# Reworked final-tile statistics for the RMS norms: weighted matmul for the last channel tile, earlier squares, split PSUM sums

A Trainium2 kernel in Tile, reviewed for correctness before it was run.

## The reference

~~~python
import math
import jax, jax.numpy as jnp
from jax import lax
import numpy as np
D_MODEL = 2048
BATCH = 1
SEQ = 256
DEPTH = 2
GRID_W = 64
CTX_LEN = 256
N_MIXERS = 2
MIXER_S5 = 0
MIXER_POOL = 1
S5_GROUP = 16
S5_GROUPS = D_MODEL // S5_GROUP
S5_STATE = 64
S5_DT_MIN = 0.001
S5_DT_MAX = 0.1
POOL_WINDOWS = (2, 4, 8, 16)
POOL_GROUPS = len(POOL_WINDOWS)
POOL_CH = D_MODEL // POOL_GROUPS
D_FF = ((8 * D_MODEL // 3 + 255) // 256) * 256
N_MOD = 6
RMS_EPS = 1e-6
POS_BASE = 10000.0
N_S5_LAYERS = (DEPTH + 1) // 2
N_POOL_LAYERS = DEPTH // 2
kernel_name = "hybrid_s5_pool_convffn_dit"
def _rmsnorm(x, g):
    xf = x.astype(jnp.float32)
    y = xf * lax.rsqrt(jnp.mean(xf * xf, axis=-1, keepdims=True) + RMS_EPS)
    return (y * g.astype(jnp.float32)).astype(x.dtype)
def _modulate(xn, shift, scale):
    return xn * (1 + scale) + shift
def _grid_pos_emb(n_tokens, dim):
    rows = n_tokens // GRID_W
    r, col = jnp.meshgrid(jnp.arange(rows, dtype=jnp.float32),
                          jnp.arange(GRID_W, dtype=jnp.float32), indexing="ij")
    quarter = dim // 4
    omega = 1.0 / (POS_BASE ** (jnp.arange(quarter, dtype=jnp.float32) / quarter))
    def enc(p):
        ang = p.reshape(-1, 1) * omega[None, :]
        return jnp.concatenate([jnp.sin(ang), jnp.cos(ang)], axis=-1)
    return jnp.concatenate([enc(r), enc(col)], axis=-1)
def _ssm_combine(e1, e2):
    a1r, a1i, b1r, b1i = e1
    a2r, a2i, b2r, b2i = e2
    return (a2r * a1r - a2i * a1i,
            a2r * a1i + a2i * a1r,
            a2r * b1r - a2i * b1i + b2r,
            a2r * b1i + a2i * b1r + b2i)
def _s5_discretize(lam_re, lam_im, log_step, b_re, b_im):
    f32 = jnp.float32
    lam_re, lam_im = lam_re.astype(f32), lam_im.astype(f32)
    b_re, b_im = b_re.astype(f32), b_im.astype(f32)
    dt = jnp.exp(log_step.astype(f32))[:, None]
    mag = jnp.exp(lam_re * dt)
    abar_re = mag * jnp.cos(lam_im * dt)
    abar_im = mag * jnp.sin(lam_im * dt)
    nr, ni = abar_re - 1.0, abar_im
    den = lam_re * lam_re + lam_im * lam_im
    fr = (nr * lam_re + ni * lam_im) / den
    fi = (ni * lam_re - nr * lam_im) / den
    bbar_re = fr[..., None] * b_re - fi[..., None] * b_im
    bbar_im = fr[..., None] * b_im + fi[..., None] * b_re
    return abar_re, abar_im, bbar_re, bbar_im
def _s5_states(u_g, abar_re, abar_im, bbar_re, bbar_im, reverse, h0=None):
    b_re = jnp.einsum("blgc,gpc->blgp", u_g, bbar_re)
    b_im = jnp.einsum("blgc,gpc->blgp", u_g, bbar_im)
    if h0 is not None:
        h0_re, h0_im = h0
        first = -1 if reverse else 0
        b_re = b_re.at[:, first].add(abar_re * h0_re - abar_im * h0_im)
        b_im = b_im.at[:, first].add(abar_re * h0_im + abar_im * h0_re)
    a_re = jnp.broadcast_to(abar_re, b_re.shape)
    a_im = jnp.broadcast_to(abar_im, b_im.shape)
    _, _, h_re, h_im = lax.associative_scan(_ssm_combine, (a_re, a_im, b_re, b_im),
                                            reverse=reverse, axis=1)
    return h_re, h_im
def _s5_readout(h_re, h_im, c_re, c_im):
    return (jnp.einsum("blgp,gcp->blgc", h_re, c_re.astype(jnp.float32))
            - jnp.einsum("blgp,gcp->blgc", h_im, c_im.astype(jnp.float32)))
def _s5_glu(y, glu_w, dtype):
    z = jax.nn.gelu(y).astype(dtype)
    val, gate = jnp.split(z @ glu_w, 2, axis=-1)
    return val * jax.nn.sigmoid(gate)
def _s5_mixer(u, u_c, lam_re, lam_im, log_step, b_re, b_im, c_re, c_im, d_skip, glu_w,
              with_ctx_out):
    bsz, n_lat, dim = u.shape
    n_ctx = u_c.shape[1]
    u_g = u.astype(jnp.float32).reshape(bsz, n_lat, S5_GROUPS, S5_GROUP)
    uc_g = u_c.astype(jnp.float32).reshape(bsz, n_ctx, S5_GROUPS, S5_GROUP)
    dsk = d_skip.astype(jnp.float32).reshape(S5_GROUPS, S5_GROUP)
    y = u_g * dsk
    y_c = uc_g * dsk if with_ctx_out else None
    for direction, rev in ((0, False), (1, True)):
        disc = _s5_discretize(lam_re[direction], lam_im[direction], log_step[direction],
                              b_re[direction], b_im[direction])
        hc_re, hc_im = _s5_states(uc_g, *disc, reverse=rev)
        end = 0 if rev else -1
        h_re, h_im = _s5_states(u_g, *disc, reverse=rev, h0=(hc_re[:, end], hc_im[:, end]))
        y = y + _s5_readout(h_re, h_im, c_re[direction], c_im[direction])
        if with_ctx_out:
            y_c = y_c + _s5_readout(hc_re, hc_im, c_re[direction], c_im[direction])
    out = _s5_glu(y.reshape(bsz, n_lat, dim), glu_w, u.dtype)
    out_c = _s5_glu(y_c.reshape(bsz, n_ctx, dim), glu_w, u.dtype) if with_ctx_out else None
    return out, out_c
def _pool_mixer(u, w, scale):
    bsz, n_tok, dim = u.shape
    uf = u.astype(jnp.float32)
    csum = jnp.concatenate([jnp.zeros((bsz, 1, dim), jnp.float32),
                            jnp.cumsum(uf, axis=1)], axis=1)
    t = jnp.arange(n_tok)
    groups = []
    for g, win in enumerate(POOL_WINDOWS):
        lo = jnp.clip(t - win // 2, 0, n_tok - 1)
        hi = jnp.clip(t + win // 2 - 1, 0, n_tok - 1)
        ch = slice(g * POOL_CH, (g + 1) * POOL_CH)
        cs = csum[:, :, ch]
        cnt = (hi - lo + 1).astype(jnp.float32)[None, :, None]
        groups.append((cs[:, hi + 1] - cs[:, lo]) / cnt - uf[:, :, ch])
    p = jnp.stack(groups, axis=2).astype(u.dtype)
    y = jnp.einsum("blgc,gcd->blgd", p, w).reshape(bsz, n_tok, dim)
    return y * scale
def _conv_ffn(u, up, conv, conv_b, down):
    h = u @ up
    hp = jnp.pad(h, ((0, 0), (1, 1), (0, 0)))
    h = hp[:, :-2] * conv[0] + hp[:, 1:-1] * conv[1] + hp[:, 2:] * conv[2] + conv_b
    val, gate = jnp.split(h, 2, axis=-1)
    return (jax.nn.silu(gate) * val) @ down
def setup_inputs(seed: int = 0) -> dict:
    key = jax.random.key(seed)
    ks = jax.random.split(key, 24)
    f32 = jnp.float32
    nrm = lambda k, shp: jax.random.normal(k, shp, f32)
    G, P, C = S5_GROUPS, S5_STATE, S5_GROUP
    s5_lam_re = -0.5 + 0.01 * nrm(ks[5], (N_S5_LAYERS, 2, G, P))
    s5_lam_im = math.pi * jnp.arange(P, dtype=f32) + 0.01 * nrm(ks[6], (N_S5_LAYERS, 2, G, P))
    s5_log_step = jax.random.uniform(ks[7], (N_S5_LAYERS, 2, G), f32,
                                     math.log(S5_DT_MIN), math.log(S5_DT_MAX))
    ffn_conv = 0.3 * nrm(ks[18], (DEPTH, 3, 2 * D_FF))
    ffn_conv = ffn_conv.at[:, 1].add(1.0)
    return {
        "x": nrm(ks[0], (BATCH, SEQ, D_MODEL)),
        "c": nrm(ks[1], (BATCH, D_MODEL)),
        "ctx": nrm(ks[2], (BATCH, CTX_LEN, D_MODEL)),
        "c_ctx": nrm(ks[3], (D_MODEL,)),
        "ada_w": 0.5 * D_MODEL ** -0.5 * nrm(ks[4], (DEPTH, D_MODEL, N_MOD * D_MODEL)),
        "ada_b": 0.01 * nrm(ks[8], (DEPTH, N_MOD * D_MODEL)),
        "norm_g": 1.0 + 0.05 * nrm(ks[9], (DEPTH, 4, D_MODEL)),
        "s5_lam_re": s5_lam_re,
        "s5_lam_im": s5_lam_im,
        "s5_log_step": s5_log_step,
        "s5_b_re": (2 * C) ** -0.5 * nrm(ks[10], (N_S5_LAYERS, 2, G, P, C)),
        "s5_b_im": (2 * C) ** -0.5 * nrm(ks[11], (N_S5_LAYERS, 2, G, P, C)),
        "s5_c_re": P ** -0.5 * nrm(ks[12], (N_S5_LAYERS, 2, G, C, P)),
        "s5_c_im": P ** -0.5 * nrm(ks[13], (N_S5_LAYERS, 2, G, C, P)),
        "s5_d": nrm(ks[14], (N_S5_LAYERS, D_MODEL)),
        "s5_glu_w": D_MODEL ** -0.5 * nrm(ks[15], (N_S5_LAYERS, D_MODEL, 2 * D_MODEL)),
        "pool_w": POOL_CH ** -0.5 * nrm(ks[16], (N_POOL_LAYERS, POOL_GROUPS, POOL_CH, POOL_CH)),
        "pool_scale": 1.0 + 0.1 * nrm(ks[17], (N_POOL_LAYERS, D_MODEL)),
        "ffn_up": D_MODEL ** -0.5 * nrm(ks[19], (DEPTH, D_MODEL, 2 * D_FF)),
        "ffn_conv": ffn_conv,
        "ffn_conv_b": 0.01 * nrm(ks[20], (DEPTH, 2 * D_FF)),
        "ffn_down": D_FF ** -0.5 * nrm(ks[21], (DEPTH, D_FF, D_MODEL)),
    }
def reference(x, c, ctx, c_ctx, ada_w, ada_b, norm_g, s5_lam_re, s5_lam_im, s5_log_step,
              s5_b_re, s5_b_im, s5_c_re, s5_c_im, s5_d, s5_glu_w, pool_w, pool_scale,
              ffn_up, ffn_conv, ffn_conv_b, ffn_down):
    n_lat = x.shape[1]
    x = x + _grid_pos_emb(n_lat, D_MODEL).astype(x.dtype)[None]
    cond = jax.nn.silu(c)
    cond_ctx = jax.nn.silu(c_ctx)
    h_ctx = ctx
    for i in range(DEPTH):
        kind = i % N_MIXERS
        k = i // N_MIXERS
        ctx_read = kind == MIXER_S5
        ctx_later = any(j % N_MIXERS == MIXER_S5 for j in range(i + 1, DEPTH))
        mod = jnp.split((cond @ ada_w[i] + ada_b[i])[:, None, :], N_MOD, axis=-1)
        u = _modulate(_rmsnorm(x, norm_g[i, 0]), mod[0], mod[1])
        if ctx_read or ctx_later:
            mod_c = jnp.split(cond_ctx @ ada_w[i] + ada_b[i], N_MOD)
            u_c = _modulate(_rmsnorm(h_ctx, norm_g[i, 0]), mod_c[0], mod_c[1])
        if kind == MIXER_S5:
            y, y_c = _s5_mixer(u, u_c, s5_lam_re[k], s5_lam_im[k], s5_log_step[k],
                               s5_b_re[k], s5_b_im[k], s5_c_re[k], s5_c_im[k],
                               s5_d[k], s5_glu_w[k], ctx_later)
        else:
            y = _pool_mixer(u, pool_w[k], pool_scale[k])
            y_c = _pool_mixer(u_c, pool_w[k], pool_scale[k]) if ctx_later else None
        x = x + mod[2] * _rmsnorm(y, norm_g[i, 1])
        f = _conv_ffn(_modulate(_rmsnorm(x, norm_g[i, 2]), mod[3], mod[4]),
                      ffn_up[i], ffn_conv[i], ffn_conv_b[i], ffn_down[i])
        x = x + mod[5] * _rmsnorm(f, norm_g[i, 3])
        if ctx_later:
            h_ctx = h_ctx + mod_c[2] * _rmsnorm(y_c, norm_g[i, 1])
            fc = _conv_ffn(_modulate(_rmsnorm(h_ctx, norm_g[i, 2]), mod_c[3], mod_c[4]),
                           ffn_up[i], ffn_conv[i], ffn_conv_b[i], ffn_down[i])
            h_ctx = h_ctx + mod_c[5] * _rmsnorm(fc, norm_g[i, 3])
    return x
_drawn_inputs = setup_inputs
def setup_inputs(seed=0):
    import zlib
    import numpy as np
    out = dict(_drawn_inputs(seed))
    spreads = {}
    factors = {'ctx': 33.248,
     'c_ctx': 36.995,
     'ada_b': 3.257,
     's5_lam_re': 64.0,
     'ffn_conv_b': 8.0,
     's5_lam_im': 3.144,
     's5_log_step': 4.293,
     's5_b_re': 4.318,
     's5_b_im': 4.399,
     's5_c_re': 4.35,
     's5_c_im': 4.344}
    for name, (base, spread) in spreads.items():
        noise = np.random.default_rng([zlib.crc32(name.encode()), seed]).standard_normal(out[name].shape)
        drawn = base * np.exp(spread * noise) if base else spread * noise
        out[name] = __import__('jax').numpy.asarray(drawn.astype(out[name].dtype))
    for name, factor in factors.items():
        out[name] = (out[name] * factor).astype(out[name].dtype)
    return out
~~~

## The kernel before

This version passed the check below.

Parts that the change does not touch are left out, as marked.

~~~python
import concourse.bass as bass
from concourse import mybir
F16 = mybir.dt.float16
F32 = mybir.dt.float32
I32 = mybir.dt.int32
AF = mybir.ActivationFunctionType
OP = mybir.AluOpType
PSUM = bass.MemoryType.PSUM
DRAM = bass.MemoryType.DRAM
P = 128
NT = 16
SEQ = 256
NG = 128
HG = 64
NFF = 44
WS = 128.0
EPS = 1e-6
MAGIC = 12582912.0
C_ID, C_BO, C_ON, C_MK, C_SEL, C_E = 0, 128, 256, 384, 400, 408
C_N = C_E + 1024
Q_AB, Q_NG, Q_CB, Q_PS, Q_D, Q_C = 0, 192, 320, 496, 512, 528
Q_N = Q_C + 32
ORDER = """
# ... lines 24 to 37 left out
class Net:
# ... lines 39 to 48 left out
    def ts(self, out, a, s1, op0, s2=None, op1=None):
        if op1 is None:
            self.nc.vector.tensor_scalar(out, a, s1, None, op0)
        else:
            self.nc.vector.tensor_scalar(out, a, s1, s2, op0, op1)
    def stt(self, out, a, s, b, op0, op1):
        self.nc.vector.scalar_tensor_tensor(out, a, s, b, op0, op1)
    def act(self, out, a, f, scale=1.0, bias=0.0):
        if isinstance(bias, float) and bias == 0.0:
            self.nc.scalar.activation(out, a, f, scale=scale)
        else:
            self.nc.scalar.activation(out, a, f, bias=bias, scale=scale)
    def copy(self, out, a, scale=1.0):
        self.act(out, a, AF.Copy, scale)
    def mm(self, out, l, r, start, stop):
        self.nc.tensor.matmul(out, l, r, start=start, stop=stop)
    def rsqrt(self, y, a, t):
# ... lines 66 to 171 left out
    PART = (
# ... lines 173 to 186 left out
    def feed1(self):
# ... lines 188 to 197 left out
        if k0 == 0:
            self.gv = self.mst.tile([P, nq], F32, tag="sm", name=f"gv{part}")
# ... lines 200 to 210 left out
    def finish(self):
# ... lines 212 to 218 left out
        rows = self.small.tile([P, nq], F32, tag="rows", name=f"rows{i}")
        self.copy(rows, self.gv)
        pc = self.mst.tile([P, nb, 8], F32, tag="bc", name=f"gc{i}")
# ... lines 222 to 225 left out
        pv = self.small.tile([P, 2, 4, nb], F32, tag="pcs", name=f"pcs{i}")
# ... lines 227 to 286 left out
    def glu0(self):
        self.pg0 = [self.mst.tile([P, SEQ], F32, tag=tg, name=f"pg0_{tg}") for tg in ("sm", "bc")]
        self.half_pair(self.pg0, 0)
    def run(self):
# ... lines 291 to 295 left out
        with tc.tile_pool(name="const", bufs=1) as cp, tc.tile_pool(name="mst", bufs=1, space=PSUM) as self.mst, tc.manual_schedule():
            self.con = cp.tile([P, C_E], F32, name="con")
            self.par = cp.tile([P, Q_N], F32, name="par")
            self.cpad = cp.tile([P, NT, 32], F32, name="cpad")
            self.mod = cp.tile([P, 12, 2, NT], F32, name="mod")
            self.Z = cp.tile([P, 4096], F32, name="Z")
            self.st = [cp.tile([P, 2048], F32, name=f"st{i}") for i in range(4)]
            self.G = cp.tile([P, 12288], F32, name="G")
            self.XW = cp.tile([P, 8192], F32, name="XW")
            self.X, self.WL = self.XW[:, 0:4096], self.XW[:, 4096:8192]
            self.Y = cp.tile([P, 4160], F32, name="Y")
            self.WH = cp.tile([P, 4096], F32, name="WH")
# ... lines 308 to 313 left out
            sg = cp.tile([P, NT, 2], F32, name="sg")
# ... lines 315 to 322 left out
    def s5(self):
        tc, nc, A = self.tc, self.nc, self.A
        con, par = self.con, self.par
        with tc.tile_pool(name="s5c", bufs=1) as cp, tc.tile_pool(name="tb", bufs=2) as tb, tc.tile_pool(
            name="small", bufs=1
        ) as self.small, tc.tile_pool(name="s5y", bufs=1, space=PSUM) as pp, tc.tile_pool(name="s5tr", bufs=2, space=PSUM) as ptr:
# ... lines 329 to 331 left out
            Z = [self.Z[:, i * 2048 : (i + 1) * 2048] for i in range(2)]
            U = self.Y.rearrange("p (g k) -> p g k", k=64)
            Bb = self.WH[:, 0:3072].rearrange("p (v x) -> p v x", v=3)
            TA = self.WH[:, 3072:4032].rearrange("p (k v g) -> p k v g", k=5, v=3)
            QX = cp.tile([P, 3, 8, HG], F32, name="QX")
            QY = self.st[3][:, 0:1536].rearrange("p (v s g) -> p v s g", v=3, s=8)
            QO = cp.tile([P, 3, 8, HG], F32, name="QO")
            ab = cp.tile([P, 2, NG], F32, name="ab")
            fr = cp.tile([P, 3, NG], F32, name="fr")
            rst = cp.tile([P, 2, 32], F32, name="rst")
            ck = cp.tile([P, 4, HG], F32, name="ck")
            gsc = cp.tile([P, 4, 4], F32, name="gsc")
# ... lines 344 to 361 left out
            def stats(x, v):
                st = ptr.tile([P, 16, 32], F32, tag="tr", name=f"st{v}")
# ... lines 364 to 369 left out
            def stats2(sts):
                a = self.small.tile([P, 2, 32], F32, name="ra")
                t = self.small.tile([P, 2, 32], F32, name="rt")
# ... lines 373 to 434 left out
            def powers(h, pw):
                t = tb.tile([P, 2, 4, HG], F32, tag="t", name=f"pt{h}")
# ... lines 437 to 459 left out
            def q_a(pw):
                self.ts(TA[:, 0, 0:2], pw[:, 0:2, 7], 0.0, OP.add)
                t = self.small.tile([P, 2, HG], F32, name="qat", tag="sc1")
                for k in range(5):
                    if k < 4:
                        re, im = TA[:, k, 0], TA[:, k, 1]
                        self.mul(t[:, 0], re, re)
                        self.mul(t[:, 1], im, im)
                        self.stt(TA[:, k + 1, 1], re, 2.0, im, OP.mult, OP.mult)
                        self.sub(TA[:, k + 1, 0], t[:, 0], t[:, 1])
                    self.ts(TA[:, k, 2], TA[:, k, 1], -1.0, OP.mult)
            def gsc4(q, r, l):
                return q[:, r, :, l : l + 8].rearrange("p s g -> p g s")[:, :, :, None].to_broadcast([P, 8, 8, 16])
            def c_load(h, b):
                t = self.small.tile([P, 2, 8, 16], F32, name=f"cb{h}_{b}", tag="cb", bufs=3)
                nc.gpsimd.dma_start(t, A["c"][h * 8 + b])
                self.cb[h, b] = t
            self.cb = {}
            lag = [self.st[2][:, i * 240 : i * 240 + 240].rearrange("p (s c) -> p s c", c=16) for i in range(8)]
            self.bp = {}
            def b_ops(h, b, QB, Bk, Bt):
# ... lines 481 to 483 left out
                Cz = self.small.tile([P, 4, 2, 2, 32], F32, name=f"Cz{h}_{b}", tag="Cz", bufs=2)
                nc.gpsimd.dma_start(Cz, A["cz"][h * 8 + b])
                v = [
                    Bb[:, r, l * 16 : l * 16 + 128].rearrange("p (g c) -> p g c", c=16)[:, :, None, :].to_broadcast([P, 8, 8, 16])
# ... lines 488 to 500 left out
            def b_turn(h, b):
                bk, bt, Cz = self.bp.pop((h, b))
                for r in range(2):
                    ps = ptr.tile([P, 8, 128], F32, tag="tr", name=f"pb{h}_{b}_{r}")
# ... lines 505 to 508 left out
                lg = ptr.tile([P, 2, 512], F32, tag="tr", name=f"lg{h}_{b}")
                for e2 in range(2):
                    for r in range(2):
                        for a in range(4):
                            for dd in range(2):
                                lo = 64 * dd
                                self.mm(
                                    lg[32 * a : 32 * a + 32, dd, 0:128],
                                    Cz[lo : lo + 64, a, e2, r],
                                    bk[lo : lo + 64, r, a * 2 + e2].rearrange("p s c -> p (s c)"),
                                    e2 == 0 and r == 0,
                                    e2 == 1 and r == 1,
                                )
                L = lag[b]
                self.copy(L[:, 7:15].rearrange("p s c -> p (s c)"), lg[:, 1, 0:128])
                self.copy(L[:, 0:7].rearrange("p s c -> p (s c)"), lg[:, 0, 0:112])
                dm = self.small.tile([P, 2, 16], F32, name=f"dm{h}_{b}", tag="dm", bufs=2)
                i = h * 8 + b
                self.copy(dm[:, 0], lg[:, 0, 112:128])
                nc.gpsimd.tensor_scalar(dm[:, 1], con[:, C_MK : C_MK + 16], par[:, Q_D + i : Q_D + i + 1], None, OP.mult)
                for k in range(2):
                    nc.gpsimd.tensor_tensor(out=L[:, 7], in0=L[:, 7], in1=dm[:, k], op=OP.add)
            def s_unit(h, b, Bt):
                bt = Bt.rearrange("p (g r x) -> p g r x", g=8, r=2)
                ps = ptr.tile([P, 8, 2, 64], F32, tag="tr", name=f"pS{h}_{b}")
                for g in range(8):
                    u = U[:, b * 8 + g].rearrange("p (v k) -> p v k", v=2)
                    for r in range(2):
                        self.mm(ps[0:64, g, r], bt[:, g, r, 0:64], u, True, True)
                        self.mm(ps[64:128, g, r], bt[:, g, r, 64:128], u[:, :, ::-1], True, True)
                    if g == 3:
                        yield 1
                self.copy(St[:, 1:64, :, b * 8 : b * 8 + 8].rearrange("p k r g -> p g r k"), ps[:, :, :, 0:63])
            def tree(ga, gb):
                n, st = 16, 2
                ng = gb - ga
                for lev in range(5):
# ... lines 546 to 548 left out
                    A_ = TA[:, lev, 0, ga:gb][:, None, None, :].to_broadcast([P, n, 2, ng])
                    B_ = TA[:, lev, 1:3, ga:gb][:, None].to_broadcast([P, n, 2, ng])
                    t = [tb.tile([P, n, 2, ng], F32, tag="t", name=f"tr{self.nst}_{i}") for i in range(2)]
# ... lines 552 to 561 left out
            def scan():
                A_ = TA[:, 0, 0][:, None, :].to_broadcast([P, 2, HG])
                for k in range(31):
                    H = Sl[:, k]
                    t1 = self.small.tile([P, 2, HG], F32, name=f"sc1_{self.nst}", tag="sc1")
                    t2 = self.small.tile([P, 2, HG], F32, name=f"sc2_{self.nst}", tag="sc2")
# ... lines 568 to 573 left out
            def o_view(b):
                k = b % 3
                return self.G[:, k * 3072 : (k + 1) * 3072].rearrange("p (v g s c) -> p v g s c", v=3, g=8, s=8)
            Mm = [self.X[:, i * 1024 : (i + 1) * 1024] for i in range(4)] + [e[4][:, 1024:2048]]
            Hm = [QX.rearrange("p v s g -> p (v s g)")[:, i * 768 : (i + 1) * 768].rearrange("p (g v k) -> p g v k", g=8, v=3) for i in range(2)]
            def c_ops(h, b):
                cb = self.cb.pop((h, b))
                cd = self.small.tile([P, 8, 16], F32, name=f"cd{h}_{b}", tag="cd", bufs=2)
                O = o_view(b)
# ... lines 583 to 592 left out
            def m_turn(h, b):
                L = lag[b].rearrange("p s c -> p (s c)")
                ps = ptr.tile([P, 8, 128], F32, tag="tr", name=f"pm{h}_{b}")
# ... lines 596 to 598 left out
            def hist(b):
# ... lines 600 to 602 left out
                self.copy(Hs[64:128, :, 1:3], Sl[64:128, ::-1, :, l : l + 8].rearrange("p k r g -> p g r k"))
                nc.gpsimd.tensor_tensor(out=Hs[:, :, 0], in0=Hs[:, :, 1], in1=Hs[:, :, 2], op=OP.add)
            def y_unit(h, b):
                if b % 4 == 0:
                    self.yt[h, b // 4] = pp.tile([P, 1024], F32, tag="y", name=f"y{h}_{b}")
                y = self.yt[h, b // 4]
                O, M, Hs = o_view(b), Mm[b % 5].rearrange("p (g x) -> p g x", g=8), Hm[b % 2]
                for gg in range(2):
                    g8 = 2 * (b % 4) + gg
                    for kind in (3, 1, 2, 0):
                        for q in range(4):
                            g = gg * 4 + q
                            o = y[32 * q : 32 * q + 32, g8 * 128 : g8 * 128 + 128]
                            if kind == 3:
                                self.mm(o, U[:, b * 8 + g, 32:64], M[:, g], True, False)
                            else:
                                self.mm(o, Hs[:, g, kind], O[:, kind, g].rearrange("p s c -> p (s c)"), False, kind == 0)
                    yield 1
            def y_out(J):
                z = tb.tile([P, 8, 8, 16], F32, tag="t", name=f"gz{J}")
                self.act(z, self.yt[J // 2, J % 2].rearrange("p (g s c) -> p s g c", g=8, s=8), AF.Gelu_apprx_tanh)
                yield 1
                ps = ptr.tile([P, 8, 4, 32], F32, tag="tr", name=f"pz{J}")
# ... lines 626 to 632 left out
            def columns(J, es):
                c = slice(4 * J, 4 * J + 4)
                for v in range(2):
                    self.stt(gsc[:, 2 * v], self.mod[:, 1, v, c], 1.0, par[:, Q_NG + 4 * J : Q_NG + 4 * J + 4], OP.add, OP.mult)
                    self.ts(gsc[:, 2 * v + 1], self.mod[:, 0, v, c], 0.0, OP.add)
                pk = ptr.tile([P, 8, 4, 4], F32, tag="tr", name=f"pk{J}")
                for g in range(8):
                    self.mm(pk[:, g], es[:, g], gsc, True, True)
                j = 32 * (J % 2)
                self.copy(ck[:, :, j : j + 32].rearrange("p v (g q) -> p v g q", g=8), pk.rearrange("p g v q -> p v g q"))
            def mod_of(h, g0, g1, v):
                t = slice(32 * (1 - v), 32 * (1 - v) + 32)
                out = U[:, g0:g1, t]
                return out, rx[:, g0:g1] if h and v == 0 else out
            def modulate(h, j, v):
                s = slice(32 * j, 32 * j + 32)
# ... lines 649 to 668 left out
            def es_load():
                es[1] = tb.tile([P, 8, 128], F32, tag="t", name="es1")
                nc.gpsimd.dma_start(es[1], A["con"][:, C_E:].rearrange("p (g x) -> p g x", g=8))
            self.yt = {}
            pw = [pview(e[3]), pview(Z[1])]
            pf = [QO, QX]
            QB = [QX, QY]
# ... lines 676 to 680 left out
            ops = {
# ... lines 682 to 687 left out
                "lB": lambda: nc.sync.dma_start(Bb[:, 1:3], A["b"][1]),
                "lc": lambda: nc.gpsimd.dma_start(rc, A["cck"][:, HG:, :]),
                "lx": lambda: nc.gpsimd.dma_start(rx, A["xck"][:, HG:, :]),
                "lt": lambda: nc.gpsimd.dma_start(tab, A["pck"][:, 256:]),
                "le": es_load,
                "sc": lambda: st(0),
# ... lines 694 to 735 left out
            for tok in (s[0] for s in steps for _ in range(int(s[1]) if len(s) > 1 else 1)):
# ... lines 737 to 741 left out
                if hasattr(r, "__next__"):
                    live[tok] = r
                    next(r)
            assert not any(next(r, 0) for r in live.values())
            self.feed(-self.unit % 16)
            self.finish()
    def main(self):
        tc, nc, A = self.tc, self.nc, self.A
        par, con = self.par, self.con
        with tc.tile_pool(name="m1", bufs=1) as mp, tc.tile_pool(name="tm", bufs=2) as tm, tc.tile_pool(
            name="mps", bufs=6, space=PSUM
        ) as mps:
            mst = self.mst
            x = self.X.rearrange("p (k t) -> p k t", t=SEQ)
            ym = self.Y[:, 0:4096].rearrange("p (k t) -> p k t", t=SEQ)
            ghi, glo = (self.G[:, i * 5632 : (i + 1) * 5632].bitcast(F16).rearrange("p (k t) -> p k t", t=SEQ) for i in range(2))
            acc = self.G[:, 11264:12288].rearrange("p (v t) -> p v t", v=4)
            gac = mp.tile([P, 1024], F32, name="gac")
            ring_a = [self.st[3], mp.tile([P, 2048], F32, name="ra")]
            vec = mp.tile([P, 3, NT], F32, name="vec")
            cvs = mp.tile([P, 2, 3, 88], F32, name="cvs")
            pcm = self.G[:, 11264 : 11264 + 8 * 4 + 8 * 64]
            load, high, ensure, take, prods, uh, ul = self.load, self.high, self.ensure, self.take, self.prods, self.uh, self.ul
            uf = self.Z.rearrange("p (k t) -> p k t", t=SEQ)
            cvf = cvs.rearrange("p l w t -> p (l w t)")
            nc.gpsimd.dma_start(pcm, A["pcm"])
            nc.gpsimd.dma_start(cvf, A["cv"])
            nc.gpsimd.dma_start(x, A["xcm"])
            def position():
                self.add(
                    x[:, 0:8].rearrange("p i (r c) -> p (i r) c", c=64),
                    x[:, 0:8].rearrange("p i (r c) -> p (i r) c", c=64),
                    pcm[:, 0:32][:, :, None].to_broadcast([P, 32, 64]),
                )
                self.add(
                    x[:, 8:16].rearrange("p i (r c) -> p i r c", c=64),
                    x[:, 8:16].rearrange("p i (r c) -> p i r c", c=64),
                    pcm[:, 32:].rearrange("p (i c) -> p i c", i=8)[:, :, None, :].to_broadcast([P, 8, 4, 64]),
                )
                self.ts(cvf, cvf, 1.0 / WS, OP.mult)
            def gate(l, n, m, s):
                q = Q_NG + (l * 4 + n) * 16
                self.stt(vec[:, 0], self.mod[:, l * 6 + m, 0], s, par[:, q : q + 16], OP.mult, OP.mult)
            def scale(l, n, m):
                q = Q_NG + (l * 4 + n) * 16
                self.stt(vec[:, 1], self.mod[:, l * 6 + m, 0], 1.0, par[:, q : q + 16], OP.add, OP.mult)
            late = []
            self.hold = False
            pick = mp.tile([P, 2, 32], F32, name="pick")
            nc.gpsimd.memset(pick, 0.0)
            for r in range(2):
                nc.gpsimd.memset(pick[:, r, r : r + 1], 1.0)
            def gemv_out(m, q):
                yield 1
                self.hold = False
                if q == 0:
                    self.gr = mst.tile([P, 272], F32, tag="sm", name=f"gm{m}")
                gr = self.gr
                for j in range(4):
                    self.mm(gr[32 * j : 32 * j + 32, 0:256], pick[:, q], gac[:, j * 256 : j * 256 + 256], q == 0, q == 1)
                if q == 0:
                    return
                yield 1
                rows = tm.tile([P, 256], F32, tag="sg", name=f"gr{m}")
                self.copy(rows, gr[:, 0:256])
                yield 1
                for b in range(2):
                    self.mm(gr[:, 256 + 8 * b : 264 + 8 * b], rows[:, b * 128 : b * 128 + 128], con[:, C_SEL : C_SEL + 8], True, True)
                yield 1
                ps = gr[:, 256:272].rearrange("p (b r q) -> p r q b", b=2, r=2)
# ... lines 812 to 814 left out
            def gemv():
                base = self.unit
                todo = [(m, q, k) for m in range(self.have + 1, 12) for q in range(2) for k in range(0, NT, 2)]
                def load(u):
                    if u < len(todo):
# ... lines 820 to 823 left out
                for u, (m, q, k0) in enumerate(todo):
                    w = ring_a[u % 2].rearrange("p (k n) -> p k n", k=2)
                    for k in range(2):
# ... lines 827 to 829 left out
                        else:
                            self.stt(gac, w[:, k], c, gac, OP.mult, OP.add)
                        if k0 + k == NT - 1:
                            late.append(gemv_out(m, q))
                            self.hold = True
                        if k == 1:
                            load(u + 2)
                        yield
                self.rate = 0.0
                while True:
                    yield
            self.have = self.unit // 16 - 1
            self.credit = 0.0
            adv = gemv()
            def gemv_late():
                if late and next(late[0], 0) == 0:
                    late.clear()
            def need(m):
# ... lines 848 to 852 left out
            def some():
                self.credit += self.rate
                gemv_late()
                while self.credit >= 1.0 and not self.hold:
                    self.credit -= 1.0
                    next(adv)
            fins = []
            def step():
                for g in list(fins):
                    if next(g, 0) == 0:
                        fins.remove(g)
            def after(more=True):
                some()
                if more:
                    ensure(self.piece + 3)
                step()
            def drain():
                while fins:
                    step()
            def pair(ps, fin, last=False):
                for k0 in (0, 8):
                    self.half_pair(ps, k0)
                    if k0:
                        fins.append(fin)
                    after(not (last and k0))
            msx = mp.tile([P, 2], F32, name="msx")
            def sums(n, i, ps, sq, s, lag=False):
                self.nq += 1
                q = acc if i == 0 else tm.tile([P, 4, SEQ], F32, tag="q", name=f"q{self.nq}", bufs=3)
                self.act(ym[:, i], ps, AF.Copy, s)
                self.act(q[:, 0], ps, AF.Square, sq)
                if n > 1:
                    self.act(q[:, 2], ym[:, i], AF.Square)
                if n == 4:
                    self.act(q[:, 3], x[:, i], AF.Square)
                yield 1
                if n > 1:
                    self.stt(q[:, 1], ym[:, i], 2.0, x[:, i], OP.mult, OP.mult)
                if i == NT - 1:
                    self.last_q = q
                elif i:
                    if lag:
                        yield 1
                    self.add(acc[:, 0:n], acc[:, 0:n], q[:, 0:n])
            self.nq = 0
            def rsqrt2(y, a, t):
                self.ts(t.bitcast(I32), a.bitcast(I32), 1, OP.logical_shift_right)
                self.ts(y.bitcast(I32), t.bitcast(I32), -1.0, OP.mult, 1597463007.0, OP.add)
                c = lambda v, i: v[:, i : i + 1]
                for k in (3.0, 12.0, 768.0):
                    for i in range(2):
                        self.ts(c(t, i), c(y, i), c(a, i), OP.mult, c(y, i), OP.mult)
                    for i in range(2):
                        self.stt(c(y, i), c(t, i), -k, c(y, i), OP.add, OP.mult)
            def norms(n, meanwhile=None):
                self.nq += 1
                def total(t, nm):
                    ps = mps.tile([P, 4, 2], F32, tag="mm", name=f"{nm}{self.nq}")
                    for v in range(n):
                        for hf in range(2):
                            self.mm(ps[:, v, hf : hf + 1], t[:, v, hf * 128 : hf * 128 + 128], self.ones[:, 0:1], True, True)
                    return ps[:, 0:n]
                sm = tm.tile([P, 4, 2], F32, tag="sa", name=f"sa{self.nq}")
                r = tm.tile([P, 2], F32, tag="r", name=f"r{self.nq}")
                w = tm.tile([P, 2, 2], F32, tag="rw", name=f"rw{self.nq}")
                t = tm.tile([P, 2, 2], F32, tag="rt", name=f"rt{self.nq}")
                bc = [pl.tile([P, SEQ], F32, tag=tg, name=f"{tg}{self.nq}bc") for pl, tg in ((mst, "bc"), (mps, "mm"))]
                dg = tm.tile([P, 2, 2, 128], F32, tag="hc", name=f"dg{self.nq}")
                for g in fins[:-1]:
                    for _ in g:
                        pass
                pa = total(acc, "pa")
                drain()
                self.ts(sm[:, 0:n], pa, 0.0, OP.add)
                self.ts(sm[:, 0], sm[:, 0], EPS, OP.add)
                if n == 4:
                    self.ts(sm[:, 3], sm[:, 3], EPS, OP.add)
                self.add(sm[:, 0:n], sm[:, 0:n], total(self.last_q, "pq"))
                if meanwhile:
                    meanwhile()
                if n == 4:
                    self.ts(msx, sm[:, 3], 0.0, OP.add)
                def spread(v):
                    for hf in range(2):
                        self.ts(dg[:, v, hf], self.ident, w[:, v, hf : hf + 1], OP.mult, -0.25, OP.mult)
                    for hf in range(2):
                        self.mm(bc[v][:, hf * 128 : hf * 128 + 128], self.ones, dg[:, v, hf], True, True)
                c = lambda v, i: v[:, i : i + 1]
                rsqrt2(w[:, 0], sm[:, 0], t[:, 0])
                spread(0)
                if n == 1:
                    return bc
                self.ts(r, w[:, 0], -1.0 / 8192.0, OP.mult)
                for i in range(2):
                    self.ts(c(t[:, 0], i), c(sm[:, 2], i), c(r, i), OP.mult, c(sm[:, 1], i), OP.add)
                for i in range(2):
                    self.ts(c(msx, i), c(t[:, 0], i), c(r, i), OP.mult, c(msx, i), OP.add)
                rsqrt2(w[:, 1], msx, t[:, 1])
                spread(1)
                return bc
            def chain(bc, sh, parted=True):
                parts = [(0, 1), (1, 2)] + [(i, i + 2) for i in range(2, NT, 2)]
                tl = {}
                def op_t(a, b):
                    self.mul(ym[:, a:b], ym[:, a:b], bc[0][:, None, :].to_broadcast([P, b - a, SEQ]))
                def op_x(a, b):
                    self.add(x[:, a:b], x[:, a:b], ym[:, a:b])
                def op_r(a, b):
                    t = uf[:, a:b]
                    if parted:
                        t = tl[a] = tm.tile([P, 2, SEQ], F32, tag="u", name=f"u{self.nq}_{a}", bufs=3)
                    self.mul(t[:, : b - a], x[:, a:b], bc[1][:, None, :].to_broadcast([P, b - a, SEQ]))
                    for i in range(a, b):
                        self.act(t[:, i - a], t[:, i - a], AF.Identity, vec[:, 1, i : i + 1], sh[:, i : i + 1])
                    if parted:
                        self.copy(self.zh[a // 8][:, a % 8 : a % 8 + b - a], t[:, : b - a])
                def op_lo(a, b):
                    if not parted:
                        return
                    s = slice(a % 8, a % 8 + b - a)
                    self.sub(self.zl[a // 8][:, s], tl.pop(a)[:, : b - a], self.zh[a // 8][:, s])
# ... lines 974 to 982 left out
                op_lo(*parts[-1])
                yield NT
            def glu_fin(i, ps):
                sg = tm.tile([P, SEQ], F32, tag="sg", name=f"sg{i}")
                self.act(sg, ps[1], AF.Sigmoid, 1.0 / WS)
                self.stt(sg, ps[0], 1.0 / WS, sg, OP.mult, OP.mult)
                yield 1
                yield from sums(4, i, sg, 1.0, vec[:, 0, i : i + 1])
            def glu_job(i):
                ps = [mps.tile([P, SEQ], F32, tag="mm", name=f"pg{i}_{v}") for v in range(2)]
                pair(ps, glu_fin(i, ps), i == NT - 1)
            def up_fin(l, i, pv):
                h = tm.tile([P, 2, SEQ], F32, tag="hc", name=f"hc{l}_{i}")
                c = lambda v: v * NFF + i
                cv = lambda k, v: cvs[:, l, k, c(v) : c(v) + 1]
                for v in range(2):
                    self.act(h[:, v], pv[v], AF.Identity, cv(1, v), par[:, Q_CB + l * 88 + c(v) : Q_CB + l * 88 + c(v) + 1])
                for v in range(2):
                    self.stt(h[:, v, 1:SEQ], pv[v][:, 0 : SEQ - 1], cv(0, v), h[:, v, 1:SEQ], OP.mult, OP.add)
                for v in range(2):
                    self.stt(h[:, v, 0 : SEQ - 1], pv[v][:, 1:SEQ], cv(2, v), h[:, v, 0 : SEQ - 1], OP.mult, OP.add)
                yield 1
                self.act(h[:, 1], h[:, 1], AF.Silu)
                self.mul(h[:, 0], h[:, 0], h[:, 1])
                yield 1
                self.copy(ghi[:, i], h[:, 0])
                self.sub(glo[:, i], h[:, 0], ghi[:, i])
            def up_first(l, bc, sh):
                p0 = self.piece
                self.piece += 4
                ensure(p0 + 1)
                pv = [mps.tile([P, SEQ], F32, tag="mm", name=f"pf{l}_{v}") for v in range(4)]
                k = 0
                for done in chain(bc, sh):
                    while k < done:
                        if k % 8 == 0:
                            ws = [[t.rearrange("p (k n) -> p k n", k=8) for t in self.parts(p0 + k // 4 + i)[1:]] for i in range(2)]
                        for i in range(2):
                            hi, lo = ws[i]
                            for v in range(2):
                                w = slice(v * 128, v * 128 + 128)
                                prods(pv[2 * i + v], hi[:, k % 8, w], lo[:, k % 8, w], uh(k), ul(k), k == 0, k == NT - 1)
                        k += 1
                        if k == 2:
                            ensure(p0 + 2)
                            high(p0 + 3)
                        if k == 6:
                            ensure(p0 + 3)
                ensure(p0 + 5)
                for i in range(2):
                    fins.append(up_fin(l, i, pv[2 * i : 2 * i + 2]))
                after()
            def up_job(l, i):
                ps = [mps.tile([P, SEQ], F32, tag="mm", name=f"pu{l}_{i}_{v}") for v in range(2)]
                pair(ps, up_fin(l, i, ps))
            def down_job(l, j):
                ps = mps.tile([P, SEQ], F32, tag="mm", name=f"pd{l}_{j}")
                for f0 in (0, 16, 32):
# ... lines 1041 to 1044 left out
                    if f0 == 32:
                        if j == 0:
                            need(l * 6 + 5)
                            gate(l, 3, 5, 1.0 / WS)
                        fins.append(sums(3 - 2 * l, j, ps, 1.0 / WS, vec[:, 0, j : j + 1]))
                        if j == NT - 1:
                            break
                    after()
            def ffn(l, bc, rates):
                self.rate = rates[0]
                up_first(l, bc, self.mod[:, l * 6 + 3, 0])
                for i in range(2, NFF):
                    up_job(l, i)
                self.rate = rates[1]
                for j in range(NT):
                    if j == NT - 1:
                        self.rate = 0.0
                    down_job(l, j)
            mem = [self.G[:, i * 2048 : (i + 1) * 2048] for i in range(5)]
            band = mem[3].rearrange("p (h g t) -> p h g t", h=2, g=4)
            wp = [mem[i].rearrange("p (k n) -> p k n", k=4) for i in (0, 1, 2, 1)]
            vts = [mem[i][:, j : j + 1024].rearrange("p (h n) -> p h n", h=2) for i in (4, 0) for j in (0, 1024)]
            def pool_load():
                nc.sync.dma_start(mem[0], A["pool"][0])
                nc.sync.dma_start(mem[1], A["pool"][1])
                nc.sync.dma_start(mem[3], A["band"])
                nc.sync.dma_start(mem[2], A["pool"][2])
            def pooling(bc):
                need(8)
                self.mul(vec[:, 2], self.mod[:, 8, 0], par[:, Q_NG + 80 : Q_NG + 96])
                self.mul(vec[:, 2], vec[:, 2], par[:, Q_PS : Q_PS + 16])
                out = chain(bc, self.mod[:, 6, 0], False)
                done = 0
                def ahead(n):
                    nonlocal done
                    while done < min(n, NT):
                        done = next(out)
                def first(g):
                    ahead(4 * g + 4)
                    pv = [mps.tile([P, 512], F32, tag="mm", name=f"pp{g}_{h}") for h in range(2)]
                    for k in range(4):
                        for h in range(2):
                            self.mm(pv[h], uf[:, 4 * g + k, h * 128 : h * 128 + 128], wp[g][:, k], k == 0, k == 3)
                    if g == 1:
                        nc.sync.dma_start(mem[1], A["pool"][3])
                    ahead(8 if g == 0 else NT)
                    if g:
                        some()
                        some()
                    if g == 1:
                        ensure(self.piece + 3)
                    for h in range(2):
                        self.copy(vts[g][:, h], pv[h])
                def second(g):
                    vt = vts[g]
                    for o in range(4):
                        ps = mps.tile([P, SEQ], F32, tag="mm", name=f"py{g}_{o}")
                        for h, a, first, last in ((0, 120, True, False), (1, 120, False, True), (0, 0, True, True)):
                            t = slice(a, 256 if a else 120)
                            self.mm(ps[:, t], vt[:, h, o * 128 : o * 128 + 128], band[:, h, g, t], first, last)
                        i = g * 4 + o
                        fins.append(sums(3, i, ps, par[:, Q_PS + i : Q_PS + i + 1], vec[:, 2, i : i + 1], True))
                        if i < NT - 1:
                            step()
                first(0)
# ... lines 1110 to 1122 left out
            self.rate = 1.45
            for i in range(NT):
                if i == NT - 2:
                    self.rate = 0.0
                if i:
# ... lines 1128 to 1146 left out
            ffn(1, bc, (0.5, 0.5))
            out = [None] * NT
            def ahead_of(i):
                ps = mps.tile([P, 512], F32, tag="mm", name=f"xo{i}")
                self.mm(ps, self.ident, x[:, i : i + 2], True, False)
                return ps
            def xs():
                for i in (0, 4, 8):
                    out[i] = ahead_of(i)
            bc = norms(1, xs)
            out[12] = ahead_of(12)
            for i in range(0, NT, 2):
                self.mul(ym[:, i : i + 2], ym[:, i : i + 2], bc[0][:, None, :].to_broadcast([P, 2, SEQ]))
                if out[i] is None:
                    self.add(x[:, i : i + 2], x[:, i : i + 2], ym[:, i : i + 2])
                else:
                    self.mm(out[i], self.ident, ym[:, i : i + 2], False, True)
                    self.copy(x[:, i : i + 2], out[i].rearrange("p (v t) -> p v t", v=2))
                nc.sync.dma_start(A["out"][:, i : i + 2], x[:, i : i + 2])
def prep(inputs):
    import numpy as np
    f = {k: np.asarray(v) for k, v in inputs.items()}
    D = {}
    col = lambda a: np.moveaxis(a.reshape(a.shape[:-1] + (-1, 128)), -1, 0)
    gam = np.arange(128).reshape(4, 4, 8).transpose(0, 2, 1).reshape(128)
    def ck(a):
        return a.reshape(32, 8, 128, 16)[:, :, gam].transpose(1, 3, 2, 0).reshape(128, 128, 32)
    x = f["x"][0]
    D["xck"] = ck(x)
# ... lines 1176 to 1179 left out
    def enc(n):
        a = np.arange(n, dtype=np.float32)[:, None] * om[None]
        return np.concatenate([np.sin(a), np.cos(a)], -1).astype(np.float32)
    er, ec = enc(4), enc(64)
    r_ck = np.broadcast_to(er.T.reshape(64, 16, 4)[gam[:64]].transpose(1, 0, 2)[None], (8, 16, 64, 4)).reshape(128, 256)
# ... lines 1185 to 1239 left out
    D["pool"] = f["pool_w"][0].reshape(4, 4, 128, 512).transpose(0, 2, 1, 3).reshape(4, 128, 2048)
    return {k: np.ascontiguousarray(v, np.float32) for k, v in D.items()}
def kernel(**inputs):
    import numpy as np
# ... lines 1244 to 1248 left out
    A = {k: nc.dram_tensor(k, v.shape, mybir.dt.from_np(v.dtype), kind="ExternalInput").ap() for k, v in arrays.items()}
    A["out"] = nc.dram_tensor("out_0_dram", (128, 16, 256), F32, kind="ExternalOutput").ap()
# ... lines 1251 to 1253 left out
    o = r.results[0]["out_0_dram"]
    return np.ascontiguousarray(o.transpose(2, 1, 0)).reshape(1, 256, 2048)
~~~

## The change

The change shortens the serial path between the last output tile of a stage and its norm factor. At the last tile, the only square computed is `Square(ps)`. The sum of squares of the gated value comes from the same matmul through a two-column right operand, `self.two`, whose second column holds the squared gate-to-scale ratio. The square of the last `x` tile is folded into `acc` at the first tile. `norms` splits its totals over three PSUM tiles, and the other sums are gathered after the first rsqrt.

~~~diff
--- before.py
+++ after.py
@@ -781,8 +781,9 @@
                 self.ts(cvf, cvf, 1.0 / WS, OP.mult)
             def gate(l, n, m, s):
                 q = Q_NG + (l * 4 + n) * 16
                 self.stt(vec[:, 0], self.mod[:, l * 6 + m, 0], s, par[:, q : q + 16], OP.mult, OP.mult)
+                self.stt(self.two[:, 1:2], vec[:, 0, 15:16], 1.0 / s**2, vec[:, 0, 15:16], OP.mult, OP.mult)
             def scale(l, n, m):
                 q = Q_NG + (l * 4 + n) * 16
                 self.stt(vec[:, 1], self.mod[:, l * 6 + m, 0], 1.0, par[:, q : q + 16], OP.add, OP.mult)
             late = []
@@ -875,17 +876,27 @@
                     if k0:
                         fins.append(fin)
                     after(not (last and k0))
             msx = mp.tile([P, 2], F32, name="msx")
+            self.two = mp.tile([P, 2], F32, name="two")
+            nc.gpsimd.memset(self.two, 1.0)
             def sums(n, i, ps, sq, s, lag=False):
                 self.nq += 1
                 q = acc if i == 0 else tm.tile([P, 4, SEQ], F32, tag="q", name=f"q{self.nq}", bufs=3)
+                end = i == NT - 1
+                if end:
+                    self.act(q[:, 0], ps, AF.Square, sq)
                 self.act(ym[:, i], ps, AF.Copy, s)
-                self.act(q[:, 0], ps, AF.Square, sq)
-                if n > 1:
-                    self.act(q[:, 2], ym[:, i], AF.Square)
-                if n == 4:
-                    self.act(q[:, 3], x[:, i], AF.Square)
+                if not end:
+                    self.act(q[:, 0], ps, AF.Square, sq)
+                    if n > 1:
+                        self.act(q[:, 2], ym[:, i], AF.Square)
+                    if n == 4:
+                        self.act(q[:, 3], x[:, i], AF.Square)
+                if n == 4 and i == 0:
+                    e = tm.tile([P, 4, SEQ], F32, tag="q", name="qx", bufs=3)
+                    self.act(e[:, 3], x[:, NT - 1], AF.Square)
+                    self.add(acc[:, 3], acc[:, 3], e[:, 3])
                 yield 1
                 if n > 1:
                     self.stt(q[:, 1], ym[:, i], 2.0, x[:, i], OP.mult, OP.mult)
                 if i == NT - 1:
@@ -905,14 +916,11 @@
                     for i in range(2):
                         self.stt(c(y, i), c(t, i), -k, c(y, i), OP.add, OP.mult)
             def norms(n, meanwhile=None):
                 self.nq += 1
-                def total(t, nm):
-                    ps = mps.tile([P, 4, 2], F32, tag="mm", name=f"{nm}{self.nq}")
-                    for v in range(n):
-                        for hf in range(2):
-                            self.mm(ps[:, v, hf : hf + 1], t[:, v, hf * 128 : hf * 128 + 128], self.ones[:, 0:1], True, True)
-                    return ps[:, 0:n]
+                def total(ps, t, v):
+                    for hf in range(2):
+                        self.mm(ps[:, v, hf : hf + 1], t[:, v, hf * 128 : hf * 128 + 128], self.ones[:, 0:1], True, True)
                 sm = tm.tile([P, 4, 2], F32, tag="sa", name=f"sa{self.nq}")
                 r = tm.tile([P, 2], F32, tag="r", name=f"r{self.nq}")
                 w = tm.tile([P, 2, 2], F32, tag="rw", name=f"rw{self.nq}")
                 t = tm.tile([P, 2, 2], F32, tag="rt", name=f"rt{self.nq}")
@@ -920,19 +928,23 @@
                 dg = tm.tile([P, 2, 2, 128], F32, tag="hc", name=f"dg{self.nq}")
                 for g in fins[:-1]:
                     for _ in g:
                         pass
-                pa = total(acc, "pa")
+                p0, pq, pa = [mps.tile([P, 4, 2], F32, tag="mm", name=f"{nm}{self.nq}") for nm in ("p0", "pq", "pa")]
+                total(p0, acc, 0)
                 drain()
-                self.ts(sm[:, 0:n], pa, 0.0, OP.add)
-                self.ts(sm[:, 0], sm[:, 0], EPS, OP.add)
-                if n == 4:
-                    self.ts(sm[:, 3], sm[:, 3], EPS, OP.add)
-                self.add(sm[:, 0:n], sm[:, 0:n], total(self.last_q, "pq"))
+                q = self.last_q
+                for hf in range(2):
+                    self.mm(pq[:, hf], q[:, 0, hf * 128 : hf * 128 + 128], self.two, True, True)
+                for v in range(1, n):
+                    total(pa, acc, v)
+                if n > 1:
+                    total(pq, q, 2)
+                by = lambda i: pq[:, 0:2, i]
+                self.ts(sm[:, 0], p0[:, 0], EPS, OP.add)
+                self.add(sm[:, 0], sm[:, 0], by(0))
                 if meanwhile:
                     meanwhile()
-                if n == 4:
-                    self.ts(msx, sm[:, 3], 0.0, OP.add)
                 def spread(v):
                     for hf in range(2):
                         self.ts(dg[:, v, hf], self.ident, w[:, v, hf : hf + 1], OP.mult, -0.25, OP.mult)
                     for hf in range(2):
@@ -941,8 +953,13 @@
                 rsqrt2(w[:, 0], sm[:, 0], t[:, 0])
                 spread(0)
                 if n == 1:
                     return bc
+                self.ts(sm[:, 1:n], pa[:, 1:n], 0.0, OP.add)
+                if n == 4:
+                    self.ts(msx, sm[:, 3], EPS, OP.add)
+                self.add(sm[:, 2], sm[:, 2], by(1))
+                self.add(sm[:, 1], sm[:, 1], pq[:, 2])
                 self.ts(r, w[:, 0], -1.0 / 8192.0, OP.mult)
                 for i in range(2):
                     self.ts(c(t[:, 0], i), c(sm[:, 2], i), c(r, i), OP.mult, c(sm[:, 1], i), OP.add)
                 for i in range(2):
@@ -1071,8 +1088,9 @@
                 nc.sync.dma_start(mem[2], A["pool"][2])
             def pooling(bc):
                 need(8)
                 self.mul(vec[:, 2], self.mod[:, 8, 0], par[:, Q_NG + 80 : Q_NG + 96])
+                self.mul(self.two[:, 1:2], vec[:, 2, 15:16], vec[:, 2, 15:16])
                 self.mul(vec[:, 2], vec[:, 2], par[:, Q_PS : Q_PS + 16])
                 out = chain(bc, self.mod[:, 6, 0], False)
                 done = 0
                 def ahead(n):
~~~

## The check

The check is the build for the chip, then a run in the instruction-level simulator with its race detector on. The run must end, and the outputs must be finite and agree with the reference within bounds. The ways it can end:

A. it passes
B. a data race: two accesses to the same memory (SBUF, PSUM or DRAM) that nothing orders, a PSUM bank conflict among them
C. a semaphore race: a wait that different increments can meet, or an increment or clear that is not ordered with a wait and can change what the wait sees
D. deadlock or hang: instructions wait on each other for ever, whether the build finds the cycle, the simulator stops, or the run times out
E. NaN or inf turns up in an output or on the way
F. wrong values: finite, but they differ from the reference by more than the check allows
G. a read of memory that was never written or still holds another tile's data, or an access out of bounds
H. the build refuses the kernel: no space, an operand or instruction that the hardware rules do not allow, or a check of the builder such as low-precision accumulation
I. the chip stops the program with an error

## The review, before the run

**Which planes of the last `q` tile are written and read.** This is the riskiest place. For `i == NT - 1`, `q` is a fresh tile of tag "q" with `bufs=3` and four planes.
- Plane 0 is written by `self.act(q[:, 0], ps, AF.Square, sq)` under `if end:`.
- Planes 2 and 3 are now under `if not end:`, so they are not written.
- After the yield, the unchanged line `self.stt(q[:, 1], ym[:, i], 2.0, x[:, i], ...)` writes plane 1.

So planes 0 and 1 exist, and planes 2 and 3 do not.

`norms` takes `q = self.last_q`. The matmul with `self.two` reads plane 0, which is fine. Then comes `if n > 1: total(pq, q, 2)`. The new `total(ps, t, v)` uses one index for both sides: `ps[:, v, hf : hf + 1]` and `t[:, v, hf * 128 : ...]`. With `v = 2` it writes `pq[:, 2]` as wanted, because `pq[:, 0:2]` already holds the two-column results. But it reads `q[:, 2]`, which the last tile never wrote.

The consumer `self.add(sm[:, 1], sm[:, 1], pq[:, 2])` shows that the cross term, plane 1, was meant. Nothing reads plane 1 of the last tile.

**What those bytes hold.** In the `n == 4` stage, tag "q" serves `qx` and then tiles 1 to 15. The tile for `i = 15` is the sixteenth, so in rotation it takes the slot of the tile for `i = 12`. That tile did write plane 2, so the bytes still belong to an earlier tile. The simulator refuses such a read. It happens in the first `norms`, after the GLU, before any output. No dependency edge helps, since no write of that plane exists for this tile.

**Scale of `self.two`.** This is a second fault, behind the first. `rsqrt2` yields -8192·rsqrt and `spread` multiplies by -0.25, so `dg` holds 2048·rsqrt. `self.ones` must bring that back to rsqrt in `bc`, so in the passing version `ones` is 1/2048, and `total` gives means. That fits adding `EPS` directly.

`self.two` is memset to 1.0, and its second column carries no 1/2048 either. The last tile is therefore weighted 2048 times too much. With even energy, `sm[:, 0]` becomes 15/16 + 128, about 129 times the mean, and the norm factor shrinks about elevenfold. Repairing the plane index alone would leave wrong values.

**Checked and found safe.**
- Ratio algebra: GLU has `sq = 1.0`. Its `gate` call is left out, but a scale of 1.0 fits. The down projection has `sq = 1/WS`, and `1.0 / s**2` removes it. Pooling squares `vec[:, 2]` before the `Q_PS` multiply, which is the wanted ratio.
- `self.two` is rewritten only after the previous norm's matmuls are issued, and the framework orders that.
- `x[:, NT - 1]` squared at `i == 0`: `acc[:, 3]` is written just before the add, and `x` does not change during the GLU stage.
- `acc` plane 0 before `drain()`: the last generator does not add into `acc`, and the others are exhausted first.
- PSUM: six "mm" banks plus two in `mst` make eight. `p0`, `pq`, `pa` and `bc[1]` need four of the six. For `n == 1`, `pa` is never written and takes no slot, as `bc[1]` already did there.
- Several `start=True` matmuls in `pq`: the Trainium skill's page "PSUM — Partial Sum Buffer" says the flag clears bits over the bank, not data, and nothing accumulates here.
- Shapes: `pq[:, hf]` is [128, 2] against `two` [128, 2], and `by(i)` is [128, 2] over halves. Each vector instruction has at most one PSUM input.
- `pa[:, 0]` is unwritten and unread, because the read is `pa[:, 1:n]`.

**Least trust:** `total(pq, q, 2)`.

A 2%, B 1%, C 1%, D 2%, E 4%, F 7%, G 80%, H 2%, I 1%

Forecast: G.

## The result

The version read memory that it had not written, or went out of bounds.

~~~text
RuntimeError: Attempt to read data for sbuf tensor q17_6031 (id: 326) accessed memory that's potentially conflicting with
  - q13_5726 (line 884, 
~~~

## The repair

A later version passed the same check. Against the failing version:

~~~diff
--- before.py
+++ after.py
@@ -777,18 +777,19 @@
                     x[:, 8:16].rearrange("p i (r c) -> p i r c", c=64),
                     x[:, 8:16].rearrange("p i (r c) -> p i r c", c=64),
                     pcm[:, 32:].rearrange("p (i c) -> p i c", i=8)[:, :, None, :].to_broadcast([P, 8, 4, 64]),
                 )
                 self.ts(cvf, cvf, 1.0 / WS, OP.mult)
             def gate(l, n, m, s):
                 q = Q_NG + (l * 4 + n) * 16
                 self.stt(vec[:, 0], self.mod[:, l * 6 + m, 0], s, par[:, q : q + 16], OP.mult, OP.mult)
                 self.stt(self.two[:, 1:2], vec[:, 0, 15:16], 1.0 / s**2, vec[:, 0, 15:16], OP.mult, OP.mult)
+                self.mul(self.two[:, 1:2], self.two[:, 1:2], self.ones[:, 0:1])
             def scale(l, n, m):
                 q = Q_NG + (l * 4 + n) * 16
                 self.stt(vec[:, 1], self.mod[:, l * 6 + m, 0], 1.0, par[:, q : q + 16], OP.add, OP.mult)
             late = []
             self.hold = False
             pick = mp.tile([P, 2, 32], F32, name="pick")
             nc.gpsimd.memset(pick, 0.0)
             for r in range(2):
                 nc.gpsimd.memset(pick[:, r, r : r + 1], 1.0)
@@ -872,19 +873,19 @@
                     step()
             def pair(ps, fin, last=False):
                 for k0 in (0, 8):
                     self.half_pair(ps, k0)
                     if k0:
                         fins.append(fin)
                     after(not (last and k0))
             msx = mp.tile([P, 2], F32, name="msx")
             self.two = mp.tile([P, 2], F32, name="two")
-            nc.gpsimd.memset(self.two, 1.0)
+            self.copy(self.two[:, 0:1], self.ones[:, 0:1])
             def sums(n, i, ps, sq, s, lag=False):
                 self.nq += 1
                 q = acc if i == 0 else tm.tile([P, 4, SEQ], F32, tag="q", name=f"q{self.nq}", bufs=3)
                 end = i == NT - 1
                 if end:
                     self.act(q[:, 0], ps, AF.Square, sq)
                 self.act(ym[:, i], ps, AF.Copy, s)
                 if not end:
                     self.act(q[:, 0], ps, AF.Square, sq)
@@ -932,19 +933,20 @@
                 p0, pq, pa = [mps.tile([P, 4, 2], F32, tag="mm", name=f"{nm}{self.nq}") for nm in ("p0", "pq", "pa")]
                 total(p0, acc, 0)
                 drain()
                 q = self.last_q
                 for hf in range(2):
                     self.mm(pq[:, hf], q[:, 0, hf * 128 : hf * 128 + 128], self.two, True, True)
                 for v in range(1, n):
                     total(pa, acc, v)
                 if n > 1:
-                    total(pq, q, 2)
+                    for hf in range(2):
+                        self.mm(pq[:, 2, hf : hf + 1], q[:, 1, hf * 128 : hf * 128 + 128], self.ones[:, 0:1], True, True)
                 by = lambda i: pq[:, 0:2, i]
                 self.ts(sm[:, 0], p0[:, 0], EPS, OP.add)
                 self.add(sm[:, 0], sm[:, 0], by(0))
                 if meanwhile:
                     meanwhile()
                 def spread(v):
                     for hf in range(2):
                         self.ts(dg[:, v, hf], self.ident, w[:, v, hf : hf + 1], OP.mult, -0.25, OP.mult)
                     for hf in range(2):
@@ -1084,18 +1086,19 @@
             def pool_load():
                 nc.sync.dma_start(mem[0], A["pool"][0])
                 nc.sync.dma_start(mem[1], A["pool"][1])
                 nc.sync.dma_start(mem[3], A["band"])
                 nc.sync.dma_start(mem[2], A["pool"][2])
             def pooling(bc):
                 need(8)
                 self.mul(vec[:, 2], self.mod[:, 8, 0], par[:, Q_NG + 80 : Q_NG + 96])
                 self.mul(self.two[:, 1:2], vec[:, 2, 15:16], vec[:, 2, 15:16])
+                self.mul(self.two[:, 1:2], self.two[:, 1:2], self.ones[:, 0:1])
                 self.mul(vec[:, 2], vec[:, 2], par[:, Q_PS : Q_PS + 16])
                 out = chain(bc, self.mod[:, 6, 0], False)
                 done = 0
                 def ahead(n):
                     nonlocal done
                     while done < min(n, NT):
                         done = next(out)
                 def first(g):
                     ahead(4 * g + 4)
~~~

## Which parts matter

Each of these was run through the same check:

- only the part of the repair at lines 941 to 941 (from `total(pq, q, 2)`) of the failing version: gave wrong values ("output 0 (1, 256, 2048): relative error 4.209e-01 (under 2e-2 is asked for); farthest at (0, 255, 1849): 2.119631052017212 for -2.068997621536255")
- the repair without its part at lines 786 to 786 (from `def scale(l, n, m):`) of the failing version: gave wrong values ("output 0 (1, 256, 2048): relative error 2.604e-01 (under 2e-2 is asked for); farthest at (0, 82, 508): 2.185927152633667 for -1.080655813217163")
- the repair without its part at lines 881 to 881 (from `nc.gpsimd.memset(self.two, 1.0)`) of the failing version: gave wrong values ("output 0 (1, 256, 2048): relative error 4.209e-01 (under 2e-2 is asked for); farthest at (0, 255, 1849): 2.1187968254089355 for -2.068997621536255")
- the repair without its part at lines 1093 to 1093 (from `self.mul(vec[:, 2], vec[:, 2], par[:, Q_PS : Q_PS + 16])`) of the failing version: gave wrong values ("output 0 (1, 256, 2048): relative error 1.675e-01 (under 2e-2 is asked for); farthest at (0, 82, 508): 1.5611011981964111 for -1.080655813217163")
- only the part of the repair at lines 786 to 786 (from `def scale(l, n, m):`) of the failing version: read memory that it had not written, or went out of bounds, as before
- only the part of the repair at lines 881 to 881 (from `nc.gpsimd.memset(self.two, 1.0)`) of the failing version: read memory that it had not written, or went out of bounds, as before

## Why

**The read that stopped the run.** For the last channel tile, `sums` now writes at most two planes of `q`. Plane 0 comes from `self.act(q[:, 0], ps, AF.Square, sq)` under `if end:`. For `n > 1`, plane 1 comes from the unchanged `self.stt(q[:, 1], ym[:, i], 2.0, x[:, i], OP.mult, OP.mult)`. Planes 2 and 3 sit under `if not end:` and stay unwritten.

`norms` then runs `total(pq, q, 2)`. The rewritten `total(ps, t, v)` uses one `v` for both sides. The call therefore writes `pq[:, 2]`, as `self.add(sm[:, 1], sm[:, 1], pq[:, 2])` expects, but it reads `q[:, 2]`. The plane that belongs there is 1, the cross term, which nothing reads for this tile.

**How the message names it.** In the `n == 4` stage `sums` gives trip `i` the count `nq = i + 1`, up to 15 for `i = 14`. `norms` then adds one, making 16. The last trip enters `sums` only inside `drain()`, since `glu_fin` yields first, so its tile is q17.

Tag "q" is filled by `qx` and then by trips 1 to 15. Trip 12 (q13) is the thirteenth tile and trip 15 (q17) the sixteenth. With `bufs=3` they share a slot. Plane 2 of that slot was last written by q13, so the simulator refuses the read. Line 884 in the message is the line that makes `q`. The count assumes that the left-out GLU calls follow the visible generators. The names agree with it.

**The second fault.** `rsqrt2` ends at -8192·rsqrt and `spread` multiplies by -0.25, giving 2048·rsqrt. `bc` is right only if `self.ones` holds 1/2048. `self.two` held 1.0 in column 0 and an unscaled squared ratio in column 1, so both sums that it forms for the last tile would come out 2048 times too large.

**The repair.** The new `q[:, 1, ...]` matmul cures the refused read by reading the plane that was written. Alone, it gave wrong values, relative error 4.209e-01. The parts at 786 and 881, each alone, left the read as before. The part at 1093 alone was not run.

The other three parts cure the scale:
- `self.copy(self.two[:, 0:1], self.ones[:, 0:1])` fixes column 0. Without it the error is 4.209e-01.
- The extra `self.mul` in `gate` fixes column 1 there. Without it the error is 2.604e-01.
- The extra `self.mul` in `pooling` does the same for its norm. Without it the error is 1.675e-01.

The runs show that the three scale parts are needed. The repair without the part at 941 was not run; that it is needed follows from the code, since the read of `q[:, 2]` would remain.

**Not settled.** The message is cut off. The definition of `ones` is left out, so 1/2048 is worked out from the code, with the three runs in agreement.

## On a chip

Both faults would give wrong numbers on a chip, which was not run. In the first `norms` call the matmul would take in trip 12's old `q[:, 2]` squares in place of the last tile's cross term, and nothing in the kernel would flag it. The missing 1/2048 would distort every norm taken through `norms`. This rests on the code and on the simulator's wrong-value runs for the scale.

## The review in hindsight

The forecast was right, for the right cause. The deciding step was to list which planes of the last `q` tile are written, then compare that list with the plane index at each read in `norms`. That exposed "With `v = 2` it writes `pq[:, 2]` as wanted" alongside a read of `q[:, 2]`. Counting the rotation of tag "q" named trip 12 as the earlier owner, and the names q17 and q13 bear this out.

The review also derived the value of `ones` from the `rsqrt2` factors and said that "Repairing the plane index alone would leave wrong values". The run of that part alone confirms it. Its figures of 129 and elevenfold were estimates, and no run measures them.

## What to carry to other kernels

When a change stops writing part of a rotating tile, list every plane that is still written and check each later read against that list. Take care where a helper uses one index for both source and destination, because here the destination slot was right and the source plane was wrong. When a new constant replaces one in a matmul, carry over any scale hidden in the old one. A first failure can mask a second, as the index fix run alone showed.
